# A change to a kernel

A Trainium2 kernel in raw Bass for eight cores. Each change is traced through the code before it is run; then its result is given, and at the end why.

## The inputs

From the reference program:

~~~python
D_MODEL = 2048
BATCH = 2
SEQ = 8192
DEPTH = 1
DEC_BATCH = 128
DEC_SEQ = 4
PAST_LEN = 16384
PAGE_SIZE = 128
HEAD_DIM = 64
N_HEADS = D_MODEL // (2 * HEAD_DIM)
N_KV_HEADS = 4
GROUP = N_HEADS // N_KV_HEADS
ATT_W = N_HEADS * HEAD_DIM
KV_W = N_KV_HEADS * HEAD_DIM
WINDOW = 128
BLOCK = WINDOW
D_CONV = D_MODEL // 2
CONV_W = 31
N_BRANCH = 2
D_FF = 4 * D_MODEL
IN_W = ATT_W + 2 * KV_W + 2 * D_CONV + N_BRANCH * D_MODEL
EPS = 1e-6
NEG = -1e30
ATTN_SCALE = HEAD_DIM ** -0.5
kernel_name = "hybrid_swa_sink_conformer_gated_decode_step"
def setup_inputs(seed: int = 0) -> dict:
    key = jax.random.key(seed)
    ks = jax.random.split(key, 24)
    f32 = jnp.float32
    def nrm(k, shape, scale):
        return jax.random.normal(k, shape, f32) * scale
    return {
        "x_prompt": nrm(ks[0], (BATCH, SEQ, D_MODEL), 1.0),
        "x_sample": nrm(ks[1], (DEC_BATCH, DEC_SEQ, D_MODEL), 1.0),
        "cache_k": nrm(ks[2], (DEPTH, DEC_BATCH, WINDOW, N_KV_HEADS, HEAD_DIM), 1.0),
        "cache_v": nrm(ks[3], (DEPTH, DEC_BATCH, WINDOW, N_KV_HEADS, HEAD_DIM), 1.0),
        "state_conv": nrm(ks[4], (DEPTH, DEC_BATCH, CONV_W - 1, D_CONV), 0.5),
        "norm1_g": 1.0 + nrm(ks[5], (DEPTH, D_MODEL), 0.02),
        "w_in": nrm(ks[6], (DEPTH, D_MODEL, IN_W), D_MODEL ** -0.5),
        "b_gate": nrm(ks[7], (DEPTH, N_BRANCH * D_MODEL), 0.01),
        "sink": nrm(ks[8], (DEPTH, N_HEADS), 0.5),
        "w_attn_o": nrm(ks[9], (DEPTH, ATT_W, D_MODEL), ATT_W ** -0.5),
        "conv_w": nrm(ks[10], (DEPTH, CONV_W, D_CONV), CONV_W ** -0.5),
        "conv_b": nrm(ks[11], (DEPTH, D_CONV), 0.01),
        "cln_g": 1.0 + nrm(ks[12], (DEPTH, D_CONV), 0.02),
        "cln_b": nrm(ks[13], (DEPTH, D_CONV), 0.01),
        "w_conv_o": nrm(ks[14], (DEPTH, D_CONV, D_MODEL), D_CONV ** -0.5),
        "w_out": nrm(ks[15], (DEPTH, D_MODEL, D_MODEL), D_MODEL ** -0.5),
        "norm2_g": 1.0 + nrm(ks[16], (DEPTH, D_MODEL), 0.02),
        "w_up": nrm(ks[17], (DEPTH, D_MODEL, D_FF), D_MODEL ** -0.5),
        "w_down": nrm(ks[18], (DEPTH, D_FF, D_MODEL), D_FF ** -0.5),
        "norm_f_g": 1.0 + nrm(ks[19], (D_MODEL,), 0.02),
    }
~~~

## The kernel

This version passes the check below. Parts that the changes do not touch are left out, as marked.

~~~python
import numpy as np
from contextlib import ExitStack
from dataclasses import dataclass
import concourse.bass as bass
import concourse.mybir as mybir
from concourse.bass_utils import run_bass_kernel_spmd
F32 = mybir.dt.float32
BF16 = mybir.dt.bfloat16
AF = mybir.ActivationFunctionType
ALU = mybir.AluOpType
AX = mybir.AxisListType
D = 2048
DFF = 8192
EPS = 1e-6
NEG = 1e30
SCALE = 0.125
NCORES = 8
NTOK = 2112
GROUPS = [dict(nb=5, b0=0, halo=128, samp=0), dict(nb=6, b0=5, halo=0, samp=0), dict(nb=5, b0=11, halo=0, samp=64)]
TMAX = 768
V_G1, V_G2, V_GF, V_BG, V_CB, V_LG, V_LB, V_SK, V_SS, V_N = 0, 16, 32, 48, 80, 88, 96, 104, 120, 121
class Done:
    def __init__(self, sem, step=1):
        self.sem, self.step, self.n, self.at = sem, step, 0, {}
    def out(self, *key):
        self.n += self.step
        self.at[key] = self.n
        return self.sem, self.step
    def of(self, *key):
        return self, self.at.get(key, 0)
    def all(self):
        return self, self.n
class Counting:
    def wait_ge(self, sem, v):
        return self
    def then_inc(self, sem, v):
        return self
    def matmul(self, **k):
        return self
    def transpose(self, **k):
        return self
    def activation(self, **k):
        return self
    def copy(self, **k):
        return self
    def memset(self, **k):
        return self
    def tensor_copy(self, **k):
        return self
    def tensor_tensor(self, **k):
        return self
    def tensor_scalar(self, **k):
        return self
    def scalar_tensor_tensor(self, **k):
        return self
    def tensor_reduce(self, **k):
        return self
    def copy_predicated(self, **k):
        return self
    def reciprocal(self, **k):
        return self
    def dma_start(self, **k):
        return self
class Engine:
    def __init__(self, e):
        self.e, self.seen = e, {}
    def wait_ge(self, done, v):
        if self.seen.get(id(done), 0) < v:
            self.seen[id(done)] = v
            self.e.wait_ge(done.sem, v)
# ... lines 71 to 89 left out
def build():
    nc = bass.Bass("TRN2", target_bir_lowering=False)
    es = ExitStack()
    with es:
        def din(name, shape, dt=F32):
            return nc.dram_tensor(name, list(shape), dt, kind="ExternalInput").ap()
        def dout(name, shape, dt=F32):
            return nc.dram_tensor(name, list(shape), dt, kind="ExternalOutput").ap()
        xm = din("xm", [16, 128, 128 + NTOK])
# ... lines 99 to 117 left out
        uscr = nc.dram_tensor("uscr", [3, 8, 128, 800], BF16, kind="Internal").ap()
        sscr = nc.dram_tensor("sscr", [8, 128, 560], BF16, kind="Internal").ap()
        def sb(name, shape, dt):
            return es.enter_context(nc.sbuf_tensor(name, list(shape), dt))
        N_ = sb("N", [128, 16 * TMAX], BF16)
        R2 = sb("R2", [128, 16 * TMAX], F32)
        MIX = sb("MIX", [128, 12800], BF16)
        GT = sb("GT", [128, 6400], F32)
        wsl = [sb(f"w{i}", [128, 16, 512], BF16) for i in range(3)]
        TMP = sb("TMP", [128, 2304], F32)
        AT = sb("AT", [128, 4128], BF16)
# ... lines 129 to 139 left out
        RS = sb("RS", [128, TMAX], F32)
# ... lines 141 to 145 left out
        ps = [es.enter_context(nc.psum_tensor(f"ps{i}", [128, 512], F32)) for i in range(8)]
        psb = [p[:, :].bitcast(BF16) for p in ps]
        def done(name, step=1):
            return Done(es.enter_context(nc.semaphore(name)), step)
        MM, AC, VE, PO = done("pe_sums"), done("act_tiles"), done("dve_tiles"), done("pool_tiles")
# ... lines 151 to 154 left out
        L_us = [done(f"stored_u{i}", 16) for i in range(2)]
        L_ss = [done(f"stored_s{i}", 16) for i in range(2)]
        L_ub, L_kc, L_vc, L_vs8 = done("land_ub", 16), done("land_kc", 16), done("land_vc", 16), done("land_vs8", 16)
        L_wd = [done(f"land_wd{i}", 16) for i in range(8)]
        L_X = [done(f"land_X{i}", 16) for i in range(4)]
        L_xr = [done(f"land_xr{i}", 16) for i in range(8)]
        L_y = [done(f"stored_y{i}", 16) for i in range(8)]
        L_o = [done(f"stored_o{i}", 16) for i in range(5)]
        nf = N_[:, :]
# ... lines 164 to 171 left out
        PT = AT[:, 2080:2080 + 2048]
# ... lines 173 to 185 left out
        def mk(g):
            G = Grp()
# ... lines 188 to 209 left out
            def view(nk, c):
                nonlocal o
                v = r2b[:, o:o + nk * c].rearrange("p (k c) -> p k c", c=c)
                o += nk * c
                return v
            G.vt = view(G.nb + 1 + (1 if G.SA else 0), 256)
            G.kT = view(2, G.KW)
            G.uT = view(8, G.UW)
            if G.SA:
                G.ub = view(8, 560).rearrange("p k (r b) -> p k r b", b=16)
                G.qS0 = None
            o = max(o, 16 * G.NM)
            G.qT = view(8, G.NM)
            G.sT = view(8, G.NM)
            assert o <= 32 * TMAX, o
            G.h = r2f[:, 0:16 * G.NM].rearrange("p (k c) -> p k c", c=G.NM)
            G.c = r2f[:, 0:8 * G.NM].rearrange("p (k c) -> p k c", c=G.NM)
            G.mix = mxb[:, 0:16 * G.NM].rearrange("p (k c) -> p k c", c=G.NM)
# ... lines 228 to 257 left out
            G.S, G.R = tf[:, 0:G.NM], tf[:, 768:768 + G.NM]
            return G
        Gs = [mk(g) for g in range(len(GROUPS))]
        slabs = []
        for G in Gs:
            slabs += ([2, 3] if G.HL else [3, 2]) + [0, 1, 5, 4, 6] + list(range(7, 23))
            ups = [[23 + 4 * fb + sl for sl in range(4)] for fb in range(4)]
# ... lines 265 to 272 left out
        def put(kind, G=None, **k):
            it = It(kind, G, **k)
            plan.append(it)
            return it
        def take(r, by, *key):
            at[r] = (at.get(r, -1) + 1) % len(rings[r])
            b = rings[r][at[r]]
            old = held.get(b)
            held[b] = (by, key)
            return b, old
        def slab():
            here[0] += 1
            put("slab", i=here[0])
        def dense(kind, G, by, *key, **k):
            b, free = take("d", by, *key)
            it = put(kind, G, i=here[0], b=b, free=free, **k)
            slab_last[here[0]] = (kind, G.g, it.a, it.m, it.c)
            return it
        nst = [0]
        acc = {}
        def stat(it, which):
            key = (it.G.g, which, it.c)
            it.free2 = acc.get(key)
            if it.free2 is None:
                acc[key] = (AC, ("sq0",) + key)
            else:
                it.n = nst[0]
                nst[0] += 1
                acc[key] = (PO, ("acc", it.n))
            G = it.G
            G.summed[which, it.c] = acc[key]
        nring = [0]
        def run(main, side=None, per=1.0):
            credit = 0.0
            for _ in main:
                credit += per
                while side is not None and credit >= 1.0:
                    credit -= 1.0
                    if next(side, "end") == "end":
                        side = None
            return side
        def drain(g):
            if g is not None:
                for _ in g:
                    pass
        def norm_first(G):
            put("xs_load", G)
            for x in range(2):
                b, free = take("d", AC, "rs", G.g, x)
                put("xs_sq", G, c=x, b=b, free=free)
                put("rstd1", G, c=x, b=b)
                for k in range(16):
                    put("xs_row", G, c=x, m=k)
# ... lines 326 to 339 left out
        def norm_apply(G):
            put("xa", G, m=0, a=1)
            put("xa", G, m=1, a=1)
            yield
            for k in range(16):
                put("xa_row", G, m=k)
                if k + 2 < 16:
                    put("xa", G, m=k + 2, a=1)
                yield
        def ua_stage(G, hf):
            slab()
            for m in range(4):
                for c in range(2):
                    dense("ua", G, AC, "ua", G.g, hf, m, c, a=hf, m=m, c=c)
                    yield
        def ub_stage(G, hf):
            slab()
            if hf == 0:
                put("ub0", G)
            for m in range(4):
                for c in range(2):
                    dense("ub", G, AC, "tu", G.g, hf, m, c, a=hf, m=m, c=c, n=nring[0])
                    nring[0] += 1
                    yield
            put("us", G, a=hf)
# ... lines 365 to 378 left out
        def q_stage(G, hf):
            slab()
            for m in range(4):
                for c in range(2):
                    dense("q", G, VE, "q", G.g, hf, m, c, a=hf, m=m, c=c)
                    yield
# ... lines 385 to 423 left out
        def att_stage(G):
# ... lines 425 to 434 left out
            G.units = units
            for k in range(n + 3):
                x = units[k] if k < n else None
                if 0 <= k - 3 < n:
                    y = units[k - 3]
                    if y[0] == "p":
                        flag = k % 2 == 1
                        b, free = take("O", AC if flag else VE, "ya", G.g, y[2], y[1])
                        put("att_v", G, m=k - 3, u=y, b=b, free=free, flag=flag)
                    else:
                        b, free = take("O", VE, "ya", G.g, 0, "s", y[1])
                        put("smp_v", G, m=k - 3, u=y, b=b, free=free)
                if x and x[0] == "p":
                    b, free = take("S", AC, "cs", G.g, k, 0)
                    b2, free2 = take("S", AC, "cs", G.g, k, 1)
                    fresh = k < 2 or units[k - 1][0] == "s" or units[k - 2][0] == "s" or units[k - 2][2] != x[2]
                    put("att_s1", G, m=k, u=x, b=b, free=free, b2=b2, free2=free2, flag=fresh)
                elif x:
                    b, free = take("S", VE, "sa", G.g, k, 0)
                    b2, free2 = take("S", VE, "sa", G.g, k, 1)
                    put("smp_s", G, m=k, u=x, b=b, free=free, b2=b2, free2=free2)
                if 0 <= k - 2 < n:
                    put("att_n" if units[k - 2][0] == "p" else "smp_n", G, m=k - 2, u=units[k - 2])
                if x is None or x[0] == "p":
                    yield
                if x and x[0] == "p":
                    b, free = take("S", VE, "cp", G.g, k, 0)
                    b2, free2 = take("S", VE, "cp", G.g, k, 1)
                    put("att_s0", G, m=k, u=x, b=b, free=free, b2=b2, free2=free2)
                if 0 <= k - 2 < n:
                    y = units[k - 2]
                    if y[0] == "p":
# ... lines 467 to 475 left out
                yield
        def gate_stage(G, cb, which):
            slab()
            for m in range(4):
                for c in range(2):
                    dense("gate", G, AC, "gate", G.g, which, cb, m, c, a=cb * 2 + which, m=m, c=c)
                    yield
        def mix_stage(G, cb, side=None):
            slab()
            if cb == 0:
                for m in range(4):
                    for c in range(2):
                        dense("ao", G, VE, "ao", G.g, cb, m, c, a=cb, m=m, c=c)
                        yield
                drain(side)
                for c in range(2):
                    for m in range(4):
                        dense("co", G, VE, "co", G.g, cb, m, c, a=cb, m=m, c=c)
                        yield
            else:
                for m in range(4):
                    for c in range(2):
                        dense("ao", G, VE, "ao", G.g, cb, m, c, a=cb, m=m, c=c)
                        dense("co", G, VE, "co", G.g, cb, m, c, a=cb, m=m, c=c)
                        yield
        def fin_stat(G, c, which):
            b, free = take("d", AC, "root", G.g, which, c)
            put("root", G, a=which, c=c, b=b, free=free)
        def out_stage(G):
            for m in range(8):
                put("xr", G, m=m)
            for cb in range(4):
                slab()
                for mm_ in range(4):
                    m = cb * 4 + mm_
                    for c in range(2):
                        stat(dense("out", G, VE, "h", G.g, m, c, m=m, c=c), 0)
                        yield
                    if m + 8 < 16:
                        put("xr", G, m=m + 8)
        def up_stage(G, fb):
            cnt = 0
            for sl in range(4):
                slab()
                for m in range(4):
                    for c in range(2):
                        it = dense("up", G, VE, "rl", G.g, fb, sl * 4 + m, c, a=fb, m=sl * 4 + m, c=c)
                        cnt += 1
                        if fb == 0 and cnt <= 2:
                            fin_stat(G, cnt - 1, 0)
                        put("up_out", G, a=fb, m=sl * 4 + m, c=c, b=it.b, n=nring[0])
                        nring[0] += 1
                        yield
        def dn_stage(G, fb):
            for cb in range(4):
                slab()
                order = [(mm_, c) for mm_ in range(4) for c in range(2)]
                tail = fb == 3 and cb == 3 and G.last
                if tail:
                    order = [(mm_, c) for c in range(2) for mm_ in range(4)]
                for mm_, c in order:
                    it = dense("dn", G, VE, "hd", G.g, fb, cb * 4 + mm_, c, a=fb, m=cb * 4 + mm_, c=c)
                    if fb == 3:
                        stat(it, 1)
                    if tail and c == 1:
                        if mm_ == 1:
                            fin_stat(G, 0, 1)
                        elif mm_ == 2:
                            fin_rows(G, 0, 0, 4)
                        elif mm_ == 3:
                            fin_rows(G, 0, 4, 16)
                    yield
        ny = [0]
        def store(G, m, k, c):
            put("y", G, m=m, a=k, c=c, i=ny[0])
            ny[0] += 1
        def fin_rows(G, c, m0, m1):
            for m in range(m0, m1):
                put("fin1", G, m=m, c=c)
                if m % 4 == 3 and (m < 12 or c == 0):
                    store(G, m - 3, 4, c)
                elif m > 11 and m % 2 == 1 and c == 1:
                    store(G, m - 1, 2, c)
        def fin_stage(G):
            for c in range(2):
                fin_stat(G, c, 1)
            yield
            for m in range(16):
                put("fin", G, m=m)
                if m % 2 == 1:
                    store(G, m - 1, 2, -1)
                yield
# ... lines 568 to 570 left out
        for G in Gs:
# ... lines 572 to 590 left out
            rings["d"] = list(range(8))
            for cb in range(1, 4):
                run(gate_stage(G, cb, 0))
                run(gate_stage(G, cb, 1))
                run(mix_stage(G, cb))
            run(out_stage(G))
            nxt_ = None if G.last else Gs[G.g + 1]
            run(up_stage(G, 0))
            run(up_stage(G, 1))
# ... lines 600 to 615 left out
            def freed(free):
                if free:
                    pe.wait_ge(*free[0].of(*free[1]))
            def landed(it):
                pe.wait_ge(*L_w[it.i % 3].of("slab", it.i))
            def normed(G, kc, lo, n):
                for x, (l0, w) in enumerate(G.th):
                    if l0 < lo + n and lo < l0 + w:
                        pe.wait_ge(*VE.of("nT", G.g, kc, x))
            def from_n(it, out, lo, n, m):
                G, w = it.G, wsl[it.i % 3]
                freed(it.free)
                landed(it)
                for kc in range(16):
                    normed(G, kc, lo, n)
                    ins = e.matmul(out=out, lhsT=w[:, kc, m * 128:(m + 1) * 128], rhs=G.nT[:, kc, lo:lo + n],
                                   start=(kc == 0), stop=(kc == 15))
                ins.then_inc(*MM.out(it.kind, G.g, it.a, it.m, it.c))
# ... lines 634 to 819 left out
        def scalar(e):
            act = Engine(e)
            act.wait_ge(*L_vec.of("vec"))
            for it in plan:
# ... lines 824 to 848 left out
                    e.activation(out=G.uat[:, it.m, c0 - G.ulo:c0 - G.ulo + n], in_=ps[it.b][:, 0:n], func=AF.Copy,
                                 scale=0.5).then_inc(*AC.out("ua", G.g, it.a, it.m, it.c))
                elif kind == "ub0" and not G.HL:
                    act.wait_ge(*AC.of("cu", G.g - 1))
                    e.copy(out=G.uT[:, :, 0:32], in_=cuT[:, :, :]).then_inc(*AC.out("u0", G.g))
                elif kind == "ub":
                    c0, n = G.uc[it.c]
# ... lines 856 to 861 left out
                    e.copy(out=cuT[:, :, :], in_=G.uT[:, :, G.TP:G.TP + 32]).then_inc(*AC.out("cu", G.g))
                elif kind == "kv0":
                    if G.g:
                        for by in L_y:
                            act.wait_ge(*by.of("y", G.g - 1))
                        act.wait_ge(*AC.of("ckT", G.g - 1))
                        e.copy(out=G.kT[:, :, 0:128], in_=ckT[:, :, :]).then_inc(*AC.out("k0", G.g))
# ... lines 869 to 882 left out
                    act.wait_ge(*VE.of("v", G.g, G.nb))
                    e.copy(out=cvt[:, :], in_=G.vt[:, G.nb, :]).then_inc(*AC.out("cvt", G.g))
                elif kind == "conv_out":
                    if it.m == 0:
                        for by in L_us + (L_ss if G.SA else []):
                            act.wait_ge(*by.of(G.g))
                        if G.SA:
                            act.wait_ge(*L_vs8.of(G.g))
                    for j, (c0, n, smp) in enumerate(G.segs):
                        act.wait_ge(*MM.of("conv", G.g, it.m, j))
                        e.activation(out=G.c[:, it.m, c0:c0 + n], in_=ps[it.bs[j]][:, 0:n], func=AF.Identity,
# ... lines 894 to 909 left out
                elif kind == "ln":
                    c0, n = G.ch[it.c]
                    ch = it.m
                    act.wait_ge(*VE.of("r", G.g, ch, it.c))
                    e.activation(out=G.sT[:, ch, c0:c0 + n], in_=G.c[:, ch, c0:c0 + n], func=AF.Silu,
                                 scale=vec[:, V_LG + ch:V_LG + ch + 1],
                                 bias=vec[:, V_LB + ch:V_LB + ch + 1]).then_inc(*AC.out("s", G.g, ch, it.c))
                elif kind == "att_s1":
# ... lines 918 to 921 left out
                    for hh in range(2):
                        act.wait_ge(*MM.of("s", G.g, it.m, 1, hh))
                        e.activation(out=Sp[2 * (it.m % 2) + hh][:, :, 0:128],
                                     in_=ps[it.b2 if hh else it.b][:, :].rearrange("p (g c) -> p g c", g=4),
                                     func=AF.Copy).then_inc(*AC.out("cs", G.g, it.m, hh))
                elif kind == "att_e":
                    act.wait_ge(*VE.of("nm", G.g, it.m))
# ... lines 929 to 1009 left out
        def vector(e):
# ... lines 1011 to 1016 left out
            def norm_row(G, k, x, row):
                lo, n = G.th[x]
                ve.wait_ge(*VE.of("rr", G.g, x))
                e.scalar_tensor_tensor(out=G.nT[:, k, lo:lo + n], in0=row, scalar=vec[:, V_G1 + k:V_G1 + k + 1],
                                       in1=RS[:, lo:lo + n], op0=ALU.mult,
                                       op1=ALU.mult).then_inc(*VE.out("nT", G.g, k, x))
            for it in plan:
                G, kind = it.G, it.kind
                if kind == "const":
                    e.tensor_scalar(out=hbg[:, :], in0=vec[:, V_BG:V_BG + 32], scalar1=0.5, scalar2=None,
                                    op0=ALU.mult).then_inc(*VE.out("cst1"))
                    e.tensor_scalar(out=nsk[:, :], in0=vec[:, V_SK:V_SK + 17], scalar1=-1.0, scalar2=None,
                                    op0=ALU.mult).then_inc(*VE.out("cst"))
                elif kind == "rstd1":
                    lo, n = G.th[it.c]
                    ve.wait_ge(*AC.of("rs", G.g, it.c))
                    e.reciprocal(out=RS[:, lo:lo + n], in_=RS[:, lo:lo + n]).then_inc(*VE.out("rr", G.g, it.c))
                elif kind == "xs_row":
                    ve.wait_ge(*L_xs[it.c][it.m // 4].of("xs"))
# ... lines 1036 to 1041 left out
                elif kind == "ub":
                    c0, n = G.uc[it.c]
                    ch = it.a * 4 + it.m
                    ve.wait_ge(*AC.of("tu", G.g, it.a, it.m, it.c))
                    rg = ring[it.n % 2]
                    t0 = min(c0 + n, G.HL + G.TP)
                    if G.SA and it.c == 1:
                        for out, a0, a1 in ((G.ub[:, ch, 31:35, :].rearrange("p r b -> p (r b)"), t0, G.T),
                                            (ut[:, ch, :], G.T - 96, G.T)):
                            e.scalar_tensor_tensor(out=out, in0=rg[:, a0 - c0:a1 - c0], scalar=1.0,
                                                   in1=G.uat[:, it.m, a0 - G.ulo:a1 - G.ulo], op0=ALU.add,
                                                   op1=ALU.mult).then_inc(*VE.out("ux", ch, a0))
                    e.scalar_tensor_tensor(out=G.uT[:, ch, c0 - G.HL + 32:t0 - G.HL + 32], in0=rg[:, 0:t0 - c0], scalar=1.0,
                                           in1=G.uat[:, it.m, c0 - G.ulo:t0 - G.ulo], op0=ALU.add,
                                           op1=ALU.mult).then_inc(*VE.out("ring", it.n))
                    VE.at["u", G.g, it.a, it.m, it.c] = VE.n
                elif kind == "kv0" and G.g:
                    for by in L_y:
                        ve.wait_ge(*by.of("y", G.g - 1))
                elif kind == "v":
                    t0, w = it.u
# ... lines 1063 to 1066 left out
                    e.tensor_copy(out=G.vt[0:w, it.m, :], in_=ps[it.b][0:w, 0:256]).then_inc(*VE.out("v", G.g, it.m))
                elif kind == "q":
                    c0, n = G.ch[it.c]
                    ve.wait_ge(*MM.of("q", G.g, it.a, it.m, it.c))
                    e.tensor_scalar(out=G.qT[:, it.a * 4 + it.m, c0:c0 + n], in0=ps[it.b][:, 0:n], scalar1=-SCALE,
                                    scalar2=None, op0=ALU.mult).then_inc(*VE.out("q", G.g, it.a, it.m, it.c))
                elif kind == "csum" and it.m:
                    ve.wait_ge(*AC.of("c", G.g, it.m, len(G.segs) - 1))
# ... lines 1075 to 1078 left out
                elif kind == "ln_stat":
                    c0, n = G.ch[it.c]
                    q = tf[:, 1536 + 384 * it.c:1536 + 384 * it.c + n]
                    M, R = G.S1[:, c0:c0 + n], G.S2[:, c0:c0 + n]
                    ve.wait_ge(*AC.of("lnM", G.g, it.c))
                    e.tensor_tensor(out=q, in0=M, in1=M, op=ALU.mult).then_inc(*VE.out("lnq", G.g, it.c))
                    ve.wait_ge(*VE.of("lnq", G.g, it.c))
                    ve.wait_ge(*MM.of("lnV", G.g, 1))
# ... lines 1087 to 1174 left out
                elif kind == "ao":
# ... lines 1176 to 1179 left out
                    e.scalar_tensor_tensor(out=tA, in0=tA, scalar=1.0, in1=ps[it.b][:, 0:n], op0=ALU.add,
                                           op1=ALU.mult).then_inc(*VE.out("ao", G.g, it.a, it.m, it.c))
                elif kind == "co":
                    c0, n = G.ch[it.c]
# ... lines 1184 to 1186 left out
                    e.scalar_tensor_tensor(out=gB, in0=gB, scalar=1.0, in1=ps[it.b][:, 0:n], op0=ALU.add,
                                           op1=ALU.mult).then_inc(*VE.out("co", G.g, it.a, it.m, it.c))
                    ve.wait_ge(*VE.of("ao", G.g, it.a, it.m, it.c))
                    ve.wait_ge(*VE.of("co", G.g, it.a, it.m, it.c))
                    e.tensor_tensor(out=G.mix[:, it.a * 4 + it.m, c0:c0 + n], in0=gB, in1=G.tA[:, it.m, c0:c0 + n],
                                    op=ALU.add).then_inc(*VE.out("mix", G.g, it.a, it.m, it.c))
                elif kind == "out":
                    c0, n = G.ch[it.c]
                    ve.wait_ge(*MM.of("out", G.g, 0, it.m, it.c))
                    ve.wait_ge(*L_xr[it.m % 8].of(G.g, it.m))
                    e.scalar_tensor_tensor(out=G.h[:, it.m, c0:c0 + n], in0=ps[it.b][:, 0:n], scalar=0.5,
                                           in1=G.xr[it.m % 8][:, c0:c0 + n], op0=ALU.mult,
                                           op1=ALU.add).then_inc(*VE.out("h", G.g, it.m, it.c))
                elif kind == "up_out":
                    c0, n = G.ch[it.c]
# ... lines 1202 to 1205 left out
                    e.scalar_tensor_tensor(out=ring[it.n % 2][:, 0:n], in0=ps[it.b][:, 0:n], scalar=0.0,
                                           in1=G.R[:, c0:c0 + n], op0=ALU.max,
                                           op1=ALU.mult).then_inc(*VE.out("rl", G.g, it.a, it.m, it.c))
                elif kind == "dn":
                    c0, n = G.ch[it.c]
# ... lines 1211 to 1233 left out
        def gpsimd(e):
            po = Engine(e)
            def load(j):
                if j >= 3:
                    po.wait_ge(*MM.of(*slab_last[j - 3]))
                e.dma_start(out=wsl[j % 3][:, :, :], in_=w_all[slabs[j]]).then_inc(*L_w[j % 3].out("slab", j))
            for it in plan:
                G, kind = it.G, it.kind
                if kind == "xs_load":
                    po.wait_ge(*L_xs[0][2].of("xs"))
                    load(0)
                    po.wait_ge(*L_xs[1][3].of("xs"))
                    po.wait_ge(*L_w[0].of("slab", 0))
                    load(1)
                elif kind == "slab":
                    if it.i == 0:
                        po.wait_ge(*L_w[1].of("slab", 1))
                    if it.i + 2 < len(slabs):
                        load(it.i + 2)
# ... lines 1253 to 1256 left out
                elif kind == "xa_sq" and it.m:
                    po.wait_ge(*AC.of("xsq", G.g, it.m))
                    po.wait_ge(*PO.of("xadd", G.g, it.m - 1))
                    e.tensor_tensor(out=RS[:, 0:G.T], in0=RS[:, 0:G.T], in1=G.row[it.m % 2],
                                    op=ALU.add).then_inc(*PO.out("xadd", G.g, it.m))
                elif kind == "ub0" and G.SA:
                    for by in L_y:
                        po.wait_ge(*by.of("y", G.g - 1))
                    e.dma_start(out=G.ub[:, :, 0:31, :], in_=stf[:, :, :, :]).then_inc(*L_ub.out(G.g))
                elif kind == "kc":
                    po.wait_ge(*MM.of("dn", G.g - 1, 2, 15, 1))
                    e.dma_start(out=G.Kc, in_=kcf[:, :, :, :]).then_inc(*L_kc.out(G.g))
                    e.dma_start(out=G.vca, in_=cv[0:6].rearrange("b w c -> w b c")).then_inc(*L_vc.out(G.g))
                    e.dma_start(out=G.vcb, in_=cv[6:16].rearrange("b w c -> w b c")).then_inc(*L_vc.out(G.g))
                elif kind == "wd":
                    wi = it.m % G.nwd
                    if it.m >= G.nwd:
                        po.wait_ge(*MM.of("conv", G.g, it.m - G.nwd, len(G.segs) - 1))
                    elif wi < 2 and G.g:
                        po.wait_ge(*MM.of("conv", G.g - 1, 7, len(Gs[G.g - 1].segs) - 1))
                    elif G.g:
                        po.wait_ge(*MM.of("dn", G.g - 1, 3, 15, 1))
                    else:
                        po.wait_ge(*VE.of("nT", 0, 15, 1))
                    e.dma_start(out=G.wd[wi][:, :, :], in_=wdx[it.m]).then_inc(*L_wd[wi].out(G.g, it.m))
                elif kind == "csum" and it.m:
                    po.wait_ge(*AC.of("cq", G.g, it.m))
                    if it.m > 1:
                        po.wait_ge(*PO.of("s2", G.g, it.m - 1))
                    e.tensor_tensor(out=G.S2, in0=G.S2, in1=G.cq, op=ALU.add).then_inc(*PO.out("s2", G.g, it.m))
                elif kind == "ln_e" and it.n % 2 == 0:
# ... lines 1288 to 1309 left out
                elif (kind == "out" or kind == "dn" and it.a == 3) and it.free2:
                    c0, n = G.ch[it.c]
                    q = 1536 + 384 * (it.n % 2)
                    S = G.S[:, c0:c0 + n]
# ... lines 1314 to 1316 left out
        def sync(e):
            sp = Engine(e)
            e.dma_start(out=vec[:, :], in_=vecs[:, :]).then_inc(*L_vec.out("vec"))
            for it in plan:
# ... lines 1321 to 1360 left out
                elif kind == "X":
# ... lines 1362 to 1366 left out
                    else:
                        sp.wait_ge(*VE.of("nT", 0, 15, 1))
                    sp.wait_ge(*L_us[ch // 4].of(G.g))
                    if G.SA:
                        sp.wait_ge(*L_ss[ch // 4].of(G.g))
                    for tap in range(4):
                        e.dma_start(out=G.X[i][32 * tap:32 * tap + 32, :, :],
# ... lines 1374 to 1379 left out
                elif kind == "vs8":
                    vn = G.vt[:, G.nb + 1, :]
                    sp.wait_ge(*VE.of("vs8", G.g))
                    sp.wait_ge(*VE.of("v", G.g, G.nb + 1))
                    for t in range(4):
                        for bb in range(2):
                            e.dma_start(out=vs8[t * 2 + bb:t * 2 + bb + 1, :, :],
                                        in_=vn[t * 16 + bb:t * 16 + bb + 15:2, :]).then_inc(*L_vs8.out(G.g))
                elif kind == "xr":
                    m = it.m
                    if m < 8:
                        sp.wait_ge(*VE.of("mix", G.g, 3, min(3, (3072 * (m % 4 + 1) - 1) // (4 * G.NM)) if m < 4 else 3, 1))
                    else:
                        sp.wait_ge(*VE.of("h", G.g, m - 8, 1))
                    e.dma_start(out=G.xr[m % 8], in_=xm[m, :, 128 + G.off:128 + G.off + G.NM]).then_inc(*L_xr[m % 8].out(G.g, m))
                elif kind == "cache":
                    if G.g == 0:
                        e.dma_start(out=ksn[:, :, :], in_=ck[:, 4:128, :]).then_inc(*L_o[4].out("kc"))
# ... lines 1398 to 1400 left out
                elif kind == "y":
                    m, k, j = it.m, it.a, it.i % 8
                    c0, n = (0, G.NM) if it.c < 0 else G.ch[it.c]
                    sp.wait_ge(*VE.of("fin", G.g, m + k - 1, max(it.c, 0) if it.c >= 0 else 1))
                    sp.wait_ge(*L_y[j].all())
                    e.dma_start(out=yT[m:m + k, :, G.off + c0:G.off + c0 + n].rearrange("k p c -> p k c"),
                                in_=G.h[:, m:m + k, c0:c0 + n]).then_inc(*L_y[j].out("y", G.g))
            for by in [L_vec, L_msk, L_ub, L_kc, L_vc, L_vs8] + L_w + L_us + L_ss + L_wd + L_X + L_xr + L_xa + L_o + L_y:
                sp.wait_ge(*by.all())
        for G in Gs:
            def quad(x, j, bufs=(mxf, gtf)):
                o = (x * 2 + j % 2) * 1536
                return bufs[j // 2][:, o:o + 1536]
            G.quad = quad
        assert Gs[0].T == 768
        for G in Gs:
            G.ya_by = {}
        for it in plan:
# ... lines 1419 to 1424 left out
        for by in every:
# ... lines 1426 to 1428 left out
            def _(e):
                tensor(e)
            @block.scalar
            def _(e):
                scalar(e)
            @block.vector
            def _(e):
                vector(e)
            @block.gpsimd
            def _(e):
                gpsimd(e)
            @block.sync
            def _(e):
                sync(e)
# ... lines 1443 to 1487 left out
    for cb in range(4):
# ... lines 1489 to 1504 left out
        xm = np.ascontiguousarray(np.concatenate([xpc, xsc], axis=0).T.reshape(16, 128, 128 + NTOK))
# ... lines 1506 to 1545 left out
~~~

## The check

Each version is built for the chip and then run in the instruction-level simulator with its race detector on. The run must end, and the outputs must be finite and agree with the reference within bounds. A version can fail by a data race, a semaphore race, a deadlock, NaN or inf, wrong values, a read of memory that it has not written, or a refusal by the build. The simulator fills memory that was never written with NaN and refuses most reads of bytes that still belong to an earlier tile.

## Change 1, to the kernel above

~~~diff
--- before.py
+++ after.py
@@ -157,7 +157,7 @@
         L_ub, L_kc, L_vc, L_vs8 = done("land_ub", 16), done("land_kc", 16), done("land_vc", 16), done("land_vs8", 16)
         L_wd = [done(f"land_wd{i}", 16) for i in range(8)]
         L_X = [done(f"land_X{i}", 16) for i in range(4)]
-        L_xr = [done(f"land_xr{i}", 16) for i in range(8)]
+        L_xr = [done(f"land_xr{i}", 16) for i in range(16)]
         L_y = [done(f"stored_y{i}", 16) for i in range(8)]
         L_o = [done(f"stored_o{i}", 16) for i in range(5)]
         nf = N_[:, :]
@@ -214,13 +214,17 @@
                 return v
             G.vt = view(G.nb + 1 + (1 if G.SA else 0), 256)
             G.kT = view(2, G.KW)
+            G.o_kv = (0, o)
             G.uT = view(8, G.UW)
+            G.o_u = (G.o_kv[1], o)
             if G.SA:
                 G.ub = view(8, 560).rearrange("p k (r b) -> p k r b", b=16)
-                G.qS0 = None
+            G.o_ub = (G.o_u[1], o)
             o = max(o, 16 * G.NM)
             G.qT = view(8, G.NM)
+            G.o_q = (o - 8 * G.NM, o)
             G.sT = view(8, G.NM)
+            G.o_s = (o - 8 * G.NM, o)
             assert o <= 32 * TMAX, o
             G.h = r2f[:, 0:16 * G.NM].rearrange("p (k c) -> p k c", c=G.NM)
             G.c = r2f[:, 0:8 * G.NM].rearrange("p (k c) -> p k c", c=G.NM)
@@ -258,6 +262,11 @@
             G.S, G.R = tf[:, 0:G.NM], tf[:, 768:768 + G.NM]
             return G
         Gs = [mk(g) for g in range(len(GROUPS))]
+        def stores_over(G, span):
+            if G.g == 0:
+                return []
+            two = 4 * Gs[G.g - 1].NM
+            return [L_y[j] for j in range(8) if span[0] < two * (j + 1) and two * j < span[1]]
         slabs = []
         for G in Gs:
             slabs += ([2, 3] if G.HL else [3, 2]) + [0, 1, 5, 4, 6] + list(range(7, 23))
@@ -435,6 +444,23 @@
             G.units = units
             for k in range(n + 3):
                 x = units[k] if k < n else None
+                if 0 <= k - 2 < n:
+                    put("att_n" if units[k - 2][0] == "p" else "smp_n", G, m=k - 2, u=units[k - 2])
+                if x and x[0] == "p":
+                    b, free = take("S", AC, "cs", G.g, k, 0)
+                    b2, free2 = take("S", AC, "cs", G.g, k, 1)
+                    fresh = k < 2 or units[k - 1][0] == "s" or units[k - 2][0] == "s" or units[k - 2][2] != x[2]
+                    put("att_s1", G, m=k, u=x, b=b, free=free, b2=b2, free2=free2, flag=fresh)
+                elif x:
+                    b, free = take("S", VE, "sa", G.g, k, 0)
+                    b2, free2 = take("S", VE, "sa", G.g, k, 1)
+                    put("smp_s", G, m=k, u=x, b=b, free=free, b2=b2, free2=free2)
+                if x is None or x[0] == "p":
+                    yield
+                if x and x[0] == "p":
+                    b, free = take("S", VE, "cp", G.g, k, 0)
+                    b2, free2 = take("S", VE, "cp", G.g, k, 1)
+                    put("att_s0", G, m=k, u=x, b=b, free=free, b2=b2, free2=free2)
                 if 0 <= k - 3 < n:
                     y = units[k - 3]
                     if y[0] == "p":
@@ -444,23 +470,6 @@
                     else:
                         b, free = take("O", VE, "ya", G.g, 0, "s", y[1])
                         put("smp_v", G, m=k - 3, u=y, b=b, free=free)
-                if x and x[0] == "p":
-                    b, free = take("S", AC, "cs", G.g, k, 0)
-                    b2, free2 = take("S", AC, "cs", G.g, k, 1)
-                    fresh = k < 2 or units[k - 1][0] == "s" or units[k - 2][0] == "s" or units[k - 2][2] != x[2]
-                    put("att_s1", G, m=k, u=x, b=b, free=free, b2=b2, free2=free2, flag=fresh)
-                elif x:
-                    b, free = take("S", VE, "sa", G.g, k, 0)
-                    b2, free2 = take("S", VE, "sa", G.g, k, 1)
-                    put("smp_s", G, m=k, u=x, b=b, free=free, b2=b2, free2=free2)
-                if 0 <= k - 2 < n:
-                    put("att_n" if units[k - 2][0] == "p" else "smp_n", G, m=k - 2, u=units[k - 2])
-                if x is None or x[0] == "p":
-                    yield
-                if x and x[0] == "p":
-                    b, free = take("S", VE, "cp", G.g, k, 0)
-                    b2, free2 = take("S", VE, "cp", G.g, k, 1)
-                    put("att_s0", G, m=k, u=x, b=b, free=free, b2=b2, free2=free2)
                 if 0 <= k - 2 < n:
                     y = units[k - 2]
                     if y[0] == "p":
@@ -502,7 +511,7 @@
             b, free = take("d", AC, "root", G.g, which, c)
             put("root", G, a=which, c=c, b=b, free=free)
         def out_stage(G):
-            for m in range(8):
+            for m in range(8, 16):
                 put("xr", G, m=m)
             for cb in range(4):
                 slab()
@@ -511,20 +520,23 @@
                     for c in range(2):
                         stat(dense("out", G, VE, "h", G.g, m, c, m=m, c=c), 0)
                         yield
-                    if m + 8 < 16:
-                        put("xr", G, m=m + 8)
         def up_stage(G, fb):
+            late = []
             cnt = 0
             for sl in range(4):
                 slab()
                 for m in range(4):
                     for c in range(2):
                         it = dense("up", G, VE, "rl", G.g, fb, sl * 4 + m, c, a=fb, m=sl * 4 + m, c=c)
+                        late.append((sl * 4 + m, c, it.b))
                         cnt += 1
-                        if fb == 0 and cnt <= 2:
-                            fin_stat(G, cnt - 1, 0)
-                        put("up_out", G, a=fb, m=sl * 4 + m, c=c, b=it.b, n=nring[0])
-                        nring[0] += 1
+                        if fb == 0 and cnt in (3, 4):
+                            fin_stat(G, cnt - 3, 0)
+                        if fb or cnt >= 4:
+                            for m_, c_, b_ in late:
+                                put("up_out", G, a=fb, m=m_, c=c_, b=b_, n=nring[0])
+                                nring[0] += 1
+                            late = []
                         yield
         def dn_stage(G, fb):
             for cb in range(4):
@@ -591,8 +603,12 @@
             rings["d"] = list(range(8))
             for cb in range(1, 4):
                 run(gate_stage(G, cb, 0))
+                put("xr", G, m=3 * cb - 3)
                 run(gate_stage(G, cb, 1))
+                put("xr", G, m=3 * cb - 2)
                 run(mix_stage(G, cb))
+                if cb < 3:
+                    put("xr", G, m=3 * cb - 1)
             run(out_stage(G))
             nxt_ = None if G.last else Gs[G.g + 1]
             run(up_stage(G, 0))
@@ -849,6 +865,8 @@
                     e.activation(out=G.uat[:, it.m, c0 - G.ulo:c0 - G.ulo + n], in_=ps[it.b][:, 0:n], func=AF.Copy,
                                  scale=0.5).then_inc(*AC.out("ua", G.g, it.a, it.m, it.c))
                 elif kind == "ub0" and not G.HL:
+                    for by in stores_over(G, G.o_u):
+                        act.wait_ge(*by.of("y", G.g - 1))
                     act.wait_ge(*AC.of("cu", G.g - 1))
                     e.copy(out=G.uT[:, :, 0:32], in_=cuT[:, :, :]).then_inc(*AC.out("u0", G.g))
                 elif kind == "ub":
@@ -862,7 +880,7 @@
                     e.copy(out=cuT[:, :, :], in_=G.uT[:, :, G.TP:G.TP + 32]).then_inc(*AC.out("cu", G.g))
                 elif kind == "kv0":
                     if G.g:
-                        for by in L_y:
+                        for by in stores_over(G, G.o_kv):
                             act.wait_ge(*by.of("y", G.g - 1))
                         act.wait_ge(*AC.of("ckT", G.g - 1))
                         e.copy(out=G.kT[:, :, 0:128], in_=ckT[:, :, :]).then_inc(*AC.out("k0", G.g))
@@ -883,11 +901,14 @@
                     act.wait_ge(*VE.of("v", G.g, G.nb))
                     e.copy(out=cvt[:, :], in_=G.vt[:, G.nb, :]).then_inc(*AC.out("cvt", G.g))
                 elif kind == "conv_out":
-                    if it.m == 0:
-                        for by in L_us + (L_ss if G.SA else []):
-                            act.wait_ge(*by.of(G.g))
-                        if G.SA:
-                            act.wait_ge(*L_vs8.of(G.g))
+                    lo, hi = 2 * it.m * G.NM, 2 * (it.m + 1) * G.NM
+                    for x in range(2):
+                        if lo < G.o_u[0] + (x + 1) * 4 * G.UW and G.o_u[0] + x * 4 * G.UW < hi:
+                            act.wait_ge(*L_us[x].of(G.g))
+                        if G.SA and hi > G.o_ub[0]:
+                            act.wait_ge(*L_ss[x].of(G.g))
+                    if G.SA:
+                        act.wait_ge(*L_vs8.of(G.g))
                     for j, (c0, n, smp) in enumerate(G.segs):
                         act.wait_ge(*MM.of("conv", G.g, it.m, j))
                         e.activation(out=G.c[:, it.m, c0:c0 + n], in_=ps[it.bs[j]][:, 0:n], func=AF.Identity,
@@ -910,6 +931,8 @@
                 elif kind == "ln":
                     c0, n = G.ch[it.c]
                     ch = it.m
+                    for by in stores_over(G, G.o_s):
+                        act.wait_ge(*by.of("y", G.g - 1))
                     act.wait_ge(*VE.of("r", G.g, ch, it.c))
                     e.activation(out=G.sT[:, ch, c0:c0 + n], in_=G.c[:, ch, c0:c0 + n], func=AF.Silu,
                                  scale=vec[:, V_LG + ch:V_LG + ch + 1],
@@ -1042,6 +1065,8 @@
                 elif kind == "ub":
                     c0, n = G.uc[it.c]
                     ch = it.a * 4 + it.m
+                    for by in stores_over(G, (G.o_u[0], G.o_ub[1])):
+                        ve.wait_ge(*by.of("y", G.g - 1))
                     ve.wait_ge(*AC.of("tu", G.g, it.a, it.m, it.c))
                     rg = ring[it.n % 2]
                     t0 = min(c0 + n, G.HL + G.TP)
@@ -1055,8 +1080,8 @@
                                            in1=G.uat[:, it.m, c0 - G.ulo:t0 - G.ulo], op0=ALU.add,
                                            op1=ALU.mult).then_inc(*VE.out("ring", it.n))
                     VE.at["u", G.g, it.a, it.m, it.c] = VE.n
-                elif kind == "kv0" and G.g:
-                    for by in L_y:
+                elif kind == "kv0":
+                    for by in stores_over(G, G.o_kv):
                         ve.wait_ge(*by.of("y", G.g - 1))
                 elif kind == "v":
                     t0, w = it.u
@@ -1067,6 +1092,8 @@
                     e.tensor_copy(out=G.vt[0:w, it.m, :], in_=ps[it.b][0:w, 0:256]).then_inc(*VE.out("v", G.g, it.m))
                 elif kind == "q":
                     c0, n = G.ch[it.c]
+                    for by in stores_over(G, G.o_q):
+                        ve.wait_ge(*by.of("y", G.g - 1))
                     ve.wait_ge(*MM.of("q", G.g, it.a, it.m, it.c))
                     e.tensor_scalar(out=G.qT[:, it.a * 4 + it.m, c0:c0 + n], in0=ps[it.b][:, 0:n], scalar1=-SCALE,
                                     scalar2=None, op0=ALU.mult).then_inc(*VE.out("q", G.g, it.a, it.m, it.c))
@@ -1193,9 +1220,9 @@
                 elif kind == "out":
                     c0, n = G.ch[it.c]
                     ve.wait_ge(*MM.of("out", G.g, 0, it.m, it.c))
-                    ve.wait_ge(*L_xr[it.m % 8].of(G.g, it.m))
+                    ve.wait_ge(*L_xr[it.m].of(G.g, it.m))
                     e.scalar_tensor_tensor(out=G.h[:, it.m, c0:c0 + n], in0=ps[it.b][:, 0:n], scalar=0.5,
-                                           in1=G.xr[it.m % 8][:, c0:c0 + n], op0=ALU.mult,
+                                           in1=(G.h[:, it.m, :] if it.m < 8 else G.xr[it.m - 8])[:, c0:c0 + n], op0=ALU.mult,
                                            op1=ALU.add).then_inc(*VE.out("h", G.g, it.m, it.c))
                 elif kind == "up_out":
                     c0, n = G.ch[it.c]
@@ -1260,10 +1287,12 @@
                     e.tensor_tensor(out=RS[:, 0:G.T], in0=RS[:, 0:G.T], in1=G.row[it.m % 2],
                                     op=ALU.add).then_inc(*PO.out("xadd", G.g, it.m))
                 elif kind == "ub0" and G.SA:
-                    for by in L_y:
+                    for by in stores_over(G, G.o_ub):
                         po.wait_ge(*by.of("y", G.g - 1))
                     e.dma_start(out=G.ub[:, :, 0:31, :], in_=stf[:, :, :, :]).then_inc(*L_ub.out(G.g))
                 elif kind == "kc":
+                    for by in stores_over(G, G.o_s):
+                        po.wait_ge(*by.of("y", G.g - 1))
                     po.wait_ge(*MM.of("dn", G.g - 1, 2, 15, 1))
                     e.dma_start(out=G.Kc, in_=kcf[:, :, :, :]).then_inc(*L_kc.out(G.g))
                     e.dma_start(out=G.vca, in_=cv[0:6].rearrange("b w c -> w b c")).then_inc(*L_vc.out(G.g))
@@ -1388,10 +1417,12 @@
                 elif kind == "xr":
                     m = it.m
                     if m < 8:
-                        sp.wait_ge(*VE.of("mix", G.g, 3, min(3, (3072 * (m % 4 + 1) - 1) // (4 * G.NM)) if m < 4 else 3, 1))
+                        sp.wait_ge(*AC.of("s", G.g, 7, 1))
                     else:
-                        sp.wait_ge(*VE.of("h", G.g, m - 8, 1))
-                    e.dma_start(out=G.xr[m % 8], in_=xm[m, :, 128 + G.off:128 + G.off + G.NM]).then_inc(*L_xr[m % 8].out(G.g, m))
+                        i = m - 8
+                        sp.wait_ge(*VE.of("mix", G.g, 3, min(3, (3072 * (i + 1) - 1) // (4 * G.NM)) if i < 4 else 3, 1))
+                    e.dma_start(out=G.h[:, m, :] if m < 8 else G.xr[m - 8],
+                                in_=xm[m, :, 128 + G.off:128 + G.off + G.NM]).then_inc(*L_xr[m].out(G.g, m))
                 elif kind == "cache":
                     if G.g == 0:
                         e.dma_start(out=ksn[:, :, :], in_=ck[:, 4:128, :]).then_inc(*L_o[4].out("kc"))
~~~

### Trace

1. The diff in its own order.
- `L_xr` grows from 8 to 16 semaphores.
- `mk` records spans `o_kv`, `o_u`, `o_ub`, `o_q`, `o_s` of R2 in bf16 elements and drops `G.qS0 = None`.
- `stores_over` maps a span to those of the eight `L_y` that cover it.
- `att_stage`: `att_n`/`smp_n` move first, and `att_v`/`smp_v` move behind the two score items.
- `out_stage` issues xr 8..15 only; xr 0..7 move into the cb = 1..3 loop, landing in `G.h` rows 0..7.
- `up_stage` delays the first `up_out` items and the two `root` items.
- ACT, Vector and Pool replace "all of `L_y` at kv0/ub0" by waits per span; `conv_out` waits per row.

2. Does `stores_over` name the right semaphore? `fin_stage` stores `store(G, m - 1, 2, -1)` for odd m, eight stores per group, with j = `it.i % 8`. Groups 0 and 1 take i = 0..7 and 8..15, so store j holds rows 2j and 2j+1. A row is NM fp32 = 2·NM bf16 elements, so the span is [4·NM·j, 4·NM·(j+1)), matching `two * j`. Only group 2 uses the differently shaped tail stores, and no group follows it. Each `L_y[j]` has one key `("y", g)` per group, so the value is exact.

3. Spans with numbers. NM is 640, 768, 704 (sum 2112). The widths `KW` and `UW` and the initial `o` are in left-out lines; with o = 0 and plain widths, group 1 has vt 7·256 = 1792, kT to about 3584, uT to about 9984, then o = 12288; qT 12288..18432, sT 18432..24576. Group 2 has ub reaching about 13312, past 16·704 = 11264, so qT starts there and sT ends at about 24576, which the assert allows.

4. Which R2 writers of group 1 lost the old wait? ACT kv0 keeps j = 0, 1; u0 adds `o_u`, j = 1, 2, 3. Vector `ub` waits j = 1..3, `kv0` j = 0, 1, and `q` waits j = 4..7. ACT `ln` waits `o_s`, j = 7. Question: `conv_out` rows 6 and 7 reach 12288, in the gap 9984..12288 that no recorded span covers, and store j = 4 holds 10240..12800. Vector waited for j = 4 before the first `q`, attention matmuls need qT, and matmuls complete in program order; `act.wait_ge(*MM.of("conv", ...))` then carries that order, given that conv follows attention. It must, since c lies over vt and kT. Closed.

5. Group 2, two = 3072. `ub` on Vector waits for (o_u start, o_ub end), j = 1..4; Pool waits `o_ub`, j = 2..4, before the `stf` load. c ends at 11264, j ≤ 3, reached by ACT through the Vector and stores chain. `kc` gains `stores_over(G, G.o_s)`, j = 6, 7.

6. Could a new wait hang? Formerly Vector and ACT waited for every `L_y` at kv0, and Pool at ub0. If `ub`, `q`, `ln` and `kc` lie after these in plan order, the new waits are a subset placed later, so nothing waits earlier than it did. The placement of kv0 and kc is in left-out lines; the earlier text had no other printed store wait before `ub` writes into R2, which makes sense only with kv0 ahead. No cycle is visible.

7. `conv_out` by row. Row m covers [2mNM, 2(m+1)NM). Group 2, o_u about 3456..8832: rows 0 and 1 touch neither half; row 2 (2816..4224) touches half 0; row 4 (5632..7040) touches both; row 6 has hi = 9856 > 8832 and waits for both `L_ss`. `L_vs8` is waited from row 0 on, protecting vt. Each removed wait returns before the first write that overlaps its source.

8. xr into `G.h` rows 0..7. Those rows are [0, 16·NM), exactly c. `sp.wait_ge(*AC.of("s", G.g, 7, 1))` waits for the last `ln` in ACT's strict FIFO, which reads c; statistics of c precede it because `ln` waits for `r`. Older tenants vt, kT, uT, ub were retired before `conv_out` overwrote them. The plan calls: cb = 1 gives 0, 1, 2; cb = 2 gives 3, 4, 5; cb = 3 gives 6, 7. All eight come once, after `drain(side)` of cb = 0, so the wait cannot block on later work.

9. xr 8..15 use `G.xr[m - 8]`, with the same mix formula in i; each buffer is filled once per group, so the dropped `h` wait guarded only the former second fill. `out` waits `L_xr[it.m].of(G.g, it.m)` before reading.

10. Is `out` legal in place? in0 is PSUM, in1 and out are the same fp32 SBUF range with identical patterns. One PSUM tensor input is within the Trainium skill's rule for VectorE, and with in0 in PSUM no two-port mode reorders the halves.

11. Semaphores: each `L_xr[m]` gets one 16-step per group, waited by Vector before the next group's increment can be issued through the `s` chain. Eight more names leave the visible total far below 256.

12. `up_stage`, fb = 0: up1, up2, up3, root0, up4, root1, then four `up_out`. That holds six of eight banks; up5 and up6 take the other two, and up7 reuses up1's, whose `rl` is planned earlier. From cnt = 4 each trip flushes, so `late` ends empty. `nring` still counts in (m, c) order, so `ring[n % 2]` alternates as before. R for both chunks is planned before its readers.

13. Attention order. PE now runs s1(k), s0(k), v(k−3), then the k−2 work. PT is 2048 wide, apparently one unit; v(k−3) is still placed before the k−2 block that would refill it. Vector does n(k−2) before cp(k). The S takes keep the order s1, s0, and O takes keep theirs. First trips k = 0, 1 have neither n nor v; the last, k = n+2, has only v(n−1). Lines 467 to 475 and the sample item bodies are left out and are not guessed at.

14. `qS0` was set only for the group with samples and only to None; whether a left-out line reads it is not shown.

15. Weighing. No printed line gives a fault. The riskiest new access is the xr DMA into rows 0..7 of `G.h`, closed by the wait on `AC.of("s", G.g, 7, 1)`; next is the gap of step 4, closed through `q` and the conv matmuls. What remains is in left-out placement. The forecast is a pass.

Verdict before the run: it passes the check (chance of passing: 84 in 100).

### Result

The version passed the check. It also gave the right result on a Trainium2 chip.

## Why change 1 passed

A near version failed with a semaphore race:

~~~text
SemaphoreRace: DVE (I-30018) waits for semaphore $139 land_xr0 >= 16, which can be met by SP (I-35099) (incremented it to 16) and also by SP (I-35108) (incremented it to 32): on hardware the wait may pass after either.
~~~

From that version to this one:

~~~diff
--- before.py
+++ after.py
@@ -158,5 +158,5 @@
         L_wd = [done(f"land_wd{i}", 16) for i in range(8)]
         L_X = [done(f"land_X{i}", 16) for i in range(4)]
-        L_xr = [done(f"land_xr{i}", 16) for i in range(8)]
+        L_xr = [done(f"land_xr{i}", 16) for i in range(16)]
         L_y = [done(f"stored_y{i}", 16) for i in range(8)]
         L_o = [done(f"stored_o{i}", 16) for i in range(5)]
@@ -1221,5 +1221,5 @@
                     c0, n = G.ch[it.c]
                     ve.wait_ge(*MM.of("out", G.g, 0, it.m, it.c))
-                    ve.wait_ge(*L_xr[it.m % 8].of(G.g, it.m))
+                    ve.wait_ge(*L_xr[it.m].of(G.g, it.m))
                     e.scalar_tensor_tensor(out=G.h[:, it.m, c0:c0 + n], in0=ps[it.b][:, 0:n], scalar=0.5,
                                            in1=(G.h[:, it.m, :] if it.m < 8 else G.xr[it.m - 8])[:, c0:c0 + n], op0=ALU.mult,
@@ -1423,5 +1423,5 @@
                         sp.wait_ge(*VE.of("mix", G.g, 3, min(3, (3072 * (i + 1) - 1) // (4 * G.NM)) if i < 4 else 3, 1))
                     e.dma_start(out=G.h[:, m, :] if m < 8 else G.xr[m - 8],
-                                in_=xm[m, :, 128 + G.off:128 + G.off + G.NM]).then_inc(*L_xr[m % 8].out(G.g, m))
+                                in_=xm[m, :, 128 + G.off:128 + G.off + G.NM]).then_inc(*L_xr[m].out(G.g, m))
                 elif kind == "cache":
                     if G.g == 0:
~~~

The easiest break was the `xr` landing semaphore. Rows m and m + 8 of one group used to share `L_xr[m % 8]`, and `sp.wait_ge(*VE.of("h", G.g, m - 8, 1))` put the second load behind the Vector instruction that had already passed its wait on the first. The change drops that wait: load m + 8 waits only for `mix`, so both loads can land before `out` of row m.

With eight semaphores, the near version's Vector wait `land_xr0 >= 16` can then be met by SP's increment to 16 or by SP's increment to 32, as the message says. The two SP instructions are likely rows 0 and 8 of group 0.

Here `range(16)` and `L_xr[m]` give each row its own semaphore. It rises once per group, and Vector waits for exactly that count. The next rise comes a group later, behind `AC.of("s", G.g, 7, 1)` or `mix`, both of which follow that Vector wait through `ln`'s wait on `r` and Vector's order.

The deciding rule, from the message: a wait must not be satisfiable by an increment that it did not count and that is ordered neither after the wait nor after the increments that it counted. The Trainium skill agrees, asking for one semaphore per in-flight slot. The version passed the simulator and a chip; no chip run of the near version is shown.

The trace in hindsight. Step 11 decided it: "Each `L_xr[m]` gets one 16-step per group, waited by Vector before the next group's increment".

Step 9 is false in "the dropped `h` wait guarded only the former second fill". It also ordered the second increment of the shared `L_xr[m % 8]` after Vector's first wait, and the near version's message shows the loss.

The numbers recount: NM 640, 768, 704; group 2's `ub` stores j = 1..4; six of eight banks held.

Steps 3, 4 and 6 rested on left-out starts and plan order, step 13 on a guess about `PT`. The pass settles the doubts about hanging in step 6, about `qS0` in step 14 and about attention order for this program.

To carry over. When a load loses the wait that put it behind its predecessor's consumer, check whether both increment the same semaphore, since the consumer's wait can then be met by either, unless the later increment is ordered after that wait or after the earlier increment. One semaphore per load in flight keeps each wait tied to its own landing.
